# A change to a kernel

A Trainium2 kernel in Tile. Each change is traced through the code before it is run; then its result is given, and at the end why.

## The reference

~~~python
import jax, jax.numpy as jnp
from jax import lax
import numpy as np
D_MODEL = 1024
BATCH = 1
SEQ = 512
DEPTH = 2
DEC_BATCH = 8
DEC_SEQ = 1
PAST_LEN = 4096
PAGE_SIZE = 128
N_MIXERS = 2
N_HGRN = (DEPTH + 1) // 2
N_POOL = DEPTH // 2
HGRN_EXPAND = 128
HGRN_HEADS = D_MODEL // HGRN_EXPAND
HGRN_DK = HGRN_EXPAND
HGRN_DV = D_MODEL // HGRN_HEADS
HGRN_KTOT = HGRN_HEADS * HGRN_DK
HGRN_VTOT = HGRN_HEADS * HGRN_DV
HGRN_CHUNK = 32
POOL_WINDOWS = (2, 4, 8, 16)
POOL_GROUPS = len(POOL_WINDOWS)
POOL_GW = D_MODEL // POOL_GROUPS
POOL_HIST = max(POOL_WINDOWS) - 1
D_FF = 4 * D_MODEL
EPS = 1e-6
kernel_name = "hgrn2_pool_interleaved_decode_step"
def _rmsnorm(x, g):
    xf = x.astype(jnp.float32)
    y = xf * lax.rsqrt(jnp.mean(xf * xf, axis=-1, keepdims=True) + EPS) * g.astype(jnp.float32)
    return y.astype(x.dtype)
def _gated_recurrence(q, k, v, g, s0):
    B, L, H, _ = q.shape
    C = min(HGRN_CHUNK, L)
    n = -(-L // C)
    Lp = n * C
    def chunks(a):
        a = jnp.pad(a, ((0, 0), (0, Lp - L), (0, 0), (0, 0)))
        return a.reshape(B, n, C, H, a.shape[-1]).swapaxes(0, 1)
    causal = jnp.tril(jnp.ones((C, C), dtype=bool))[None, :, :, None, None]
    def step(S, blk):
        qc, kc, vc, gc = blk
        G = jnp.cumsum(gc, axis=1)
        diff = G[:, :, None] - G[:, None, :]
        decay = jnp.exp(jnp.where(causal, diff, -jnp.inf))
        A = jnp.einsum('bthd,bshd,btshd->btsh', qc, kc, decay)
        o = (jnp.einsum('btsh,bshv->bthv', A, vc)
             + jnp.einsum('bthd,bhdv->bthv', qc * jnp.exp(G), S))
        G_last = G[:, -1]
        S = (jnp.exp(G_last)[..., None] * S
             + jnp.einsum('bshd,bshv->bhdv', kc * jnp.exp(G_last[:, None] - G), vc))
        return S, o
    S, o = lax.scan(step, s0, (chunks(q), chunks(k), chunks(v), chunks(g)))
    o = o.swapaxes(0, 1).reshape(B, Lp, H, v.shape[-1])[:, :L]
    return o, S
def _hgrn2(x, s0, norm_g, w_in, lb, onorm_g, w_out):
    B, L, _ = x.shape
    u = _rmsnorm(x, norm_g)
    proj = jnp.einsum('bld,de->ble', u, w_in).astype(jnp.float32)
    q, fz, inp, og = jnp.split(proj, [HGRN_KTOT, 2 * HGRN_KTOT, 2 * HGRN_KTOT + HGRN_VTOT], axis=-1)
    q = jax.nn.silu(q) * (HGRN_DK ** -0.5)
    f = lb + (1.0 - lb) * jax.nn.sigmoid(fz)
    k = 1.0 - f
    logf = jnp.log(f)
    hd = lambda a, d: a.reshape(B, L, HGRN_HEADS, d)
    o, s_new = _gated_recurrence(hd(q, HGRN_DK), hd(k, HGRN_DK), hd(inp, HGRN_DV),
                                 hd(logf, HGRN_DK), s0.astype(jnp.float32))
    o = o * lax.rsqrt(jnp.mean(o * o, axis=-1, keepdims=True) + EPS)
    o = o.reshape(B, L, HGRN_VTOT) * onorm_g.astype(jnp.float32) * jax.nn.sigmoid(og)
    y = jnp.einsum('ble,ed->bld', o.astype(x.dtype), w_out)
    return y, s_new.astype(s0.dtype)
def _pool(x, hist, start, norm_g, w_grp, scale):
    B, L, _ = x.shape
    u = _rmsnorm(x, norm_g)
    ext = jnp.concatenate([hist.astype(jnp.float32), u.astype(jnp.float32)], axis=1)
    cs = jnp.concatenate([jnp.zeros((B, 1, D_MODEL), jnp.float32), jnp.cumsum(ext, axis=1)], axis=1)
    P = POOL_HIST
    pos = start + jnp.arange(L)
    parts = []
    for gi, w in enumerate(POOL_WINDOWS):
        sl = slice(gi * POOL_GW, (gi + 1) * POOL_GW)
        hi = cs[:, P + 1:P + 1 + L, sl]
        lo = cs[:, P + 1 - w:P + 1 - w + L, sl]
        cnt = jnp.minimum(w, pos + 1).astype(jnp.float32)[None, :, None]
        parts.append((hi - lo) / cnt)
    pooled = jnp.concatenate(parts, axis=-1)
    z = (pooled - u.astype(jnp.float32)).reshape(B, L, POOL_GROUPS, POOL_GW)
    y = jnp.einsum('blgc,gcd->blgd', z.astype(x.dtype), w_grp).reshape(B, L, D_MODEL) * scale
    return y.astype(x.dtype), ext[:, -P:].astype(hist.dtype)
def _mlp(x, norm_g, w_up, w_down):
    h = _rmsnorm(x, norm_g)
    a = jnp.square(jax.nn.relu(jnp.einsum('bld,df->blf', h, w_up)))
    return jnp.einsum('blf,fd->bld', a, w_down)
def _trunk(x, s_hgrn, hist_pool, start, lbs, params):
    (hgrn_norm, hgrn_w_in, hgrn_onorm, hgrn_w_out, pool_norm, pool_w, pool_scale,
     mlp_norm, mlp_up, mlp_down, final_norm) = params
    new_h, new_p = [], []
    for layer in range(DEPTH):
        j = layer // N_MIXERS
        if layer % N_MIXERS == 0:
            y, s = _hgrn2(x, s_hgrn[j], hgrn_norm[j], hgrn_w_in[j], lbs[j], hgrn_onorm[j], hgrn_w_out[j])
            new_h.append(s)
        else:
            y, h = _pool(x, hist_pool[j], start, pool_norm[j], pool_w[j], pool_scale[j])
            new_p.append(h)
        x = x + y
        x = x + _mlp(x, mlp_norm[layer], mlp_up[layer], mlp_down[layer])
    return _rmsnorm(x, final_norm), jnp.stack(new_h), jnp.stack(new_p)
def setup_inputs(seed: int = 0) -> dict:
    key = jax.random.key(seed)
    ks = jax.random.split(key, 20)
    nrm = lambda k, shape, s: jax.random.normal(k, shape, jnp.float32) * s
    gain = lambda k, shape: 1.0 + nrm(k, shape, 0.05)
    return {
        "x_prompt": nrm(ks[0], (BATCH, SEQ, D_MODEL), 1.0),
        "x_sample": nrm(ks[1], (DEC_BATCH, DEC_SEQ, D_MODEL), 1.0),
        "state_hgrn": nrm(ks[2], (N_HGRN, DEC_BATCH, HGRN_HEADS, HGRN_DK, HGRN_DV), 0.5),
        "state_pool": nrm(ks[3], (N_POOL, DEC_BATCH, POOL_HIST, D_MODEL), 1.0),
        "hgrn_norm": gain(ks[4], (N_HGRN, D_MODEL)),
        "hgrn_w_in": nrm(ks[5], (N_HGRN, D_MODEL, 2 * HGRN_KTOT + 2 * HGRN_VTOT), D_MODEL ** -0.5),
        "hgrn_lb": nrm(ks[6], (N_HGRN + 1, HGRN_KTOT), 0.1),
        "hgrn_onorm": gain(ks[7], (N_HGRN, HGRN_VTOT)),
        "hgrn_w_out": nrm(ks[8], (N_HGRN, HGRN_VTOT, D_MODEL), HGRN_VTOT ** -0.5),
        "pool_norm": gain(ks[9], (N_POOL, D_MODEL)),
        "pool_w": nrm(ks[10], (N_POOL, POOL_GROUPS, POOL_GW, POOL_GW), POOL_GW ** -0.5),
        "pool_scale": gain(ks[11], (N_POOL, D_MODEL)),
        "mlp_norm": gain(ks[12], (DEPTH, D_MODEL)),
        "mlp_up": nrm(ks[13], (DEPTH, D_MODEL, D_FF), D_MODEL ** -0.5),
        "mlp_down": nrm(ks[14], (DEPTH, D_FF, D_MODEL), D_FF ** -0.5),
        "final_norm": gain(ks[15], (D_MODEL,)),
    }
def reference(x_prompt, x_sample, state_hgrn, state_pool, hgrn_norm, hgrn_w_in, hgrn_lb, hgrn_onorm,
              hgrn_w_out, pool_norm, pool_w, pool_scale, mlp_norm, mlp_up, mlp_down, final_norm):
    lbs = jnp.cumsum(jax.nn.softmax(hgrn_lb.astype(jnp.float32), axis=0), axis=0)[:N_HGRN]
    params = (hgrn_norm, hgrn_w_in, hgrn_onorm, hgrn_w_out, pool_norm, pool_w, pool_scale,
              mlp_norm, mlp_up, mlp_down, final_norm)
    b = x_prompt.shape[0]
    s0 = jnp.zeros((N_HGRN, b, HGRN_HEADS, HGRN_DK, HGRN_DV), state_hgrn.dtype)
    h0 = jnp.zeros((N_POOL, b, POOL_HIST, D_MODEL), state_pool.dtype)
    y_prompt, hgrn_p, pool_p = _trunk(x_prompt, s0, h0, 0, lbs, params)
    y_sample, hgrn_s, pool_s = _trunk(x_sample, state_hgrn, state_pool, PAST_LEN, lbs, params)
    return (y_prompt, y_sample, hgrn_p, hgrn_s, pool_p, pool_s)
_drawn_inputs = setup_inputs
def setup_inputs(seed=0):
    import zlib
    import numpy as np
    out = dict(_drawn_inputs(seed))
    spreads = {}
    factors = {}
    for name, (base, spread) in spreads.items():
        noise = np.random.default_rng([zlib.crc32(name.encode()), seed]).standard_normal(out[name].shape)
        drawn = base * np.exp(spread * noise) if base else spread * noise
        out[name] = __import__('jax').numpy.asarray(drawn.astype(out[name].dtype))
    for name, factor in factors.items():
        out[name] = (out[name] * factor).astype(out[name].dtype)
    return out
~~~

## The kernel

This version passes the check below. Parts that the changes do not touch are left out, as marked.

~~~python
from contextlib import ExitStack
import numpy as np
import concourse.bass as bass
import concourse.tile as tile
from concourse import mybir
F32 = mybir.dt.float32
F32R = mybir.dt.float32r
U8 = mybir.dt.uint8
AF = mybir.ActivationFunctionType
ALU = mybir.AluOpType
PSUM = bass.MemoryType.PSUM
P = 128
D = 1024
NT = D // P
L = 512
NB = 8
T = L + NB
HT = T // 2
H = 8
NJ = L // P
NS = NB + 1
FF = 4096
NF = FF // P
G = 8
GATED = 5
AGAIN = 3
SOON = 3
SUMS = 2
SLOTS = 24
EXTRA = 2
DEPTH = 2
FIRST_STEPS = (6, 2, 1, 1, 2, 3, 2, 2)
STEPS, NEXT_STEPS, LAST_STEPS = (6, 2, 2, 2, 2, 2, 3, 2), (5, 2, 1, 1, 2, 2, 3, 2), (3, 2, 2, 1, 1, 1, 2, 1)
SAMPLE, LAST_SAMPLE = (4, 4, 4, 1, 1), (5, 2, 3, 0, 1)
STATE = (7, 4)
EARLY = 2
WARM = 14
HIST = 15
EPS = 1e-6
QS = float(P) ** -0.5
WINS = (2, 4, 8, 16)
V_HN, V_LB0, V_LB1, V_ON, V_PN, V_PS, V_M0, V_M1, V_FN = (8 * i for i in range(9))
K_ID = 0
K_INV = K_ID + P
K_END = K_INV + 4 * 16
LEVELS = (1, 4, 16)
M_LEV = {b: 384 * i for i, b in enumerate(LEVELS)}
M_END = 384 * 3
def _constants():
# ... lines 50 to 55 left out
    for b in LEVELS:
# ... lines 57 to 62 left out
        m[:, M_LEV[b]:M_LEV[b] + 384] = np.concatenate([one, one], 1)
    return n, m
def _order():
    mlp0 = 4 * H + NT
    n = 2 * G * (NF // G)
    pool = mlp0 + n
    mlp1 = pool + 2
    down = pool - NT
    out = [(i, True) for i in range(down + 2)]
    out += [(pool + c, None) for c in range(2)]
    out += [(i, True) for i in range(down + 2, pool)]
    out += [(i, True) for i in range(down, down + AGAIN)]
    out += [(mlp1 + m, False) for m in range(G)]
    out += [(mlp1 + G + m, True) for m in range(SOON)]
    out += [(mlp1 + m, True) for m in range(G)]
    out += [(i, True) for i in range(mlp1 + G + SOON, mlp1 + n)]
    return out
class _Mix:
    def __init__(self):
        self.now = 0
        self.sides = []
        self.running = False
    def spawn(self, steps, delay=0):
        self.sides.append([self.now + delay, steps])
        if not self.running:
            self._run()
    def tick(self):
        self.now += 1
        self._run()
    def _run(self):
        self.running = True
        for side in list(self.sides):
            while side[0] <= self.now:
                try:
                    side[0] = self.now + next(side[1])
                except StopIteration:
                    self.sides.remove(side)
                    break
        self.running = False
    def drain(self):
        while self.sides:
            self.tick()
def _kernel(ctx, tc, wall, xT, vec, kst, msk, s0, hist, y_o, sp_o, ss_o, pp_o, ps_o):
    nc = tc.nc
    ctx.enter_context(tc.manual_schedule(engines={mybir.EngineType.PE}))
    cp = ctx.enter_context(tc.tile_pool(name="const", bufs=1))
    rp = ctx.enter_context(tc.tile_pool(name="raw", bufs=3))
    sp = ctx.enter_context(tc.tile_pool(name="slots", bufs=SLOTS))
    pa = ctx.enter_context(tc.tile_pool(name="pa", bufs=2, space=PSUM))
    pr = ctx.enter_context(tc.tile_pool(name="pr", bufs=4, space=PSUM))
    mix = _Mix()
    taken = [0]
    extra = []
    lent = []
    def slot(shape, name):
        if extra and name in ("wh", "wl"):
            lent.append(extra.pop()(shape, F32R, name="wx", bufs=EXTRA))
            return lent[-1]
        taken[0] += 1
        assert taken[0] <= SLOTS, (name, taken)
        return sp.tile(shape, F32R, name=name, tag="s", bufs=SLOTS)
    def give(n):
        taken[0] -= n
    def free(w):
        if len(w) == 1:
            whole_w.remove(w[0])
            return
        for t in w:
            i = next((i for i, e in enumerate(lent) if e is t), None)
            if i is None:
                give(1)
            else:
                lent.pop(i)
                extra.append(mp.tile)
    def pair(name):
        t = slot([P, 2, T], name)
        return t[:, 0, :], t[:, 1, :]
    order = _order()
    raw, ahead, halved = [], [], [0]
    whole_w = []
    depth = [DEPTH]
    def load():
        if order:
            i, parts = order.pop(0)
            if parts is None:
                w = pp.tile([P, NT, P], F32, name="poolw", bufs=2)
                pool_w.append(w)
            else:
                w = rp.tile([P, NT, P], F32, name="w")
                raw.append((w, parts))
            nc.sync.dma_start(w, wall[i].rearrange("p (k m) -> p k m", m=P))
    pool_w = []
    def split():
        w, parts = raw.pop(0)
        if not parts:
            whole_w.append(w)
            ahead.append((w,))
            return
        wh, wl = slot([P, NT, P], "wh"), slot([P, NT, P], "wl")
        ks = slice(0, NT // 2), slice(NT // 2, NT)
        def low(wait):
            for k in ks:
                yield wait
                nc.vector.tensor_tensor(wl[:, k], w[:, k], wh[:, k], op=ALU.subtract)
            halved[0] -= 1
        halved[0] += 1
        for k in ks:
            nc.scalar.copy(wh[:, k], w[:, k])
        mix.spawn(low(1 if 16 < mix.now < 230 else 0))
        ahead.append((wh, wl))
    def top_up():
        while raw and len(ahead) < depth[0] and (taken[0] + 2 <= SLOTS + len(extra) or not raw[0][1]):
            split()
        while order and len(raw) < 2 and len(raw) + halved[0] + len(whole_w) < 3:
            load()
    def weights():
        while not ahead:
            split()
        got = ahead.pop(0)
        top_up()
        return got
    def tick():
        top_up()
        mix.tick()
    vt = cp.tile([P, 72], F32, name="vt")
    kt = cp.tile([P, K_END], F32, name="kt")
    x = cp.tile([P, NT, T], F32, name="x")
# ... lines 190 to 195 left out
    mean_w = cp.tile([P, P], F32, name="mean_w")
    nc.vector.memset(mean_w, 1.0 / D)
    head_w = cp.tile([P, P], F32, name="head_w")
    nc.vector.memset(head_w, 1.0 / P)
    eps_t = cp.tile([P, 1], F32, name="eps_t")
    nc.vector.memset(eps_t, EPS)
    lb = cp.tile([P, 8], F32, name="lb")
    lb1 = cp.tile([P, 8], F32, name="lb1")
    nlb1 = cp.tile([P, 8], F32, name="nlb1")
    lmax = cp.tile([P, 8], F32, name="lmax")
    le = cp.tile([P, 2, 8], F32, name="le")
    lsum = cp.tile([P, 8], F32, name="lsum")
# ... lines 208 to 216 left out
    nc.vector.tensor_scalar(nlb1, lb1, -1.0, None, op0=ALU.mult)
    split()
    def halves(t):
        return t.rearrange("p (h n) -> p h n", h=2)
    def span(h):
        return slice(0, T) if h is None else slice(h * HT, (h + 1) * HT)
    def wide(t, h):
        return halves(t) if h is None else t[:, span(h)]
    def mm3(out, lhs, rhs, first, last):
        for n, (a, b) in enumerate(((0, 0), (0, 1), (1, 0))):
            for o, r in zip(out, rhs):
                nc.tensor.matmul(o, lhs[a], r[b], start=first and n == 0, stop=last and n == 2)
    def product(w, u, h=None):
        if h is None:
            acc = pa.tile([P, 2, 512], F32, name="acc")
            out, hs, step = [acc[:, 0, :HT], acc[:, 1, :HT]], (0, 1), 2
        else:
            acc = pr.tile([P, 512], F32, name="pr")
            out, hs, step = [acc[:, :HT]], (h,), 4
        for k in range(NT):
            if len(w) == 1:
                nc.tensor.matmul(out[0], w[0][:, k, :], u[k], start=k == 0, stop=k == NT - 1)
            else:
                mm3(out, [p[:, k, :] for p in w], [[p[:, span(i)] for p in u[k]] for i in hs], k == 0, k == NT - 1)
            if (k + 1) % step == 0:
                tick()
        return acc[:, :, :HT] if h is None else acc[:, :HT]
    def use(u, h=None):
        w = weights()
        acc = product(w, u, h)
        free(w)
        return acc
    def split_norm(u, i, g, h=None):
        gc = vt[:, g + i:g + i + 1]
        s = span(h)
        nc.scalar.activation(u[0][:, s], x[:, i, s], AF.Identity, scale=gc)
        nc.vector.scalar_tensor_tensor(u[1][:, s], x[:, i, s], gc, u[0][:, s], op0=ALU.mult, op1=ALU.subtract)
    def squares(state, pool, i, h=None, apart=False):
        s = span(h)
        if "sum" not in state:
            state["sum"] = pool.tile([P, T], F32, name="sqs", bufs=SUMS)
# ... lines 258 to 260 left out
        sq = state["sum"] if new else pool.tile([P, T], F32, name="sq", bufs=2)
# ... lines 262 to 265 left out
            nc.vector.tensor_tensor(state["sum"][:, s], state["sum"][:, s], sq[:, s], op=ALU.add)
    def rstd(r, state, pool, hs=(0, 1)):
        for h in hs:
            s = span(h)
            ps = pr.tile([P, 512], F32, name="pr")
            last = state.pop("last", None)
            nc.tensor.matmul(ps[:, :HT], mean_w, state["sum"][:, s], start=True, stop=last is None)
            if last is not None:
                nc.tensor.matmul(ps[:, :HT], mean_w, last[:, s], start=False, stop=True)
            t = pool.tile([P, HT], F32, name="Y" if pool is hp else "rs", bufs=6 if pool is hp else 2)
            nc.scalar.activation(t, ps[:, :HT], AF.Sqrt, bias=eps_t)
            nc.vector.reciprocal(r[:, s], t)
        yield 0
    hctx = ExitStack()
    hp = hctx.enter_context(tc.tile_pool(name="h", bufs=1))
    warm = hp.tile([P, NJ, P], F32, name="oT")[:, 0, :]
    nc.gpsimd.memset(warm, 0.0)
    ps = pr.tile([P, 512], F32, name="pr")
# ... lines 284 to 286 left out
    held.enter_context(tc.manual_schedule(engines={mybir.EngineType.PE, mybir.EngineType.DVE, mybir.EngineType.Activation}))
# ... lines 288 to 292 left out
    for i, (n, b) in enumerate((("og", 1), ("z", 3), ("z", 3), ("sg", 2), ("sg", 2), ("f", 1), ("k", 1), ("gs", 1))):
        t = hp.tile([P, T], F32, name=n, bufs=b)
# ... lines 295 to 302 left out
    mt = hp.tile([P, M_END], U8, name="mt")
    nc.sync.dma_start(kt, kst)
    for c in range(0, M_END, 384):
        mf = hp.tile([P, 384], F32, name="W", bufs=2)
        nc.sync.dma_start(mf, msk[:, c:c + 384])
        nc.gpsimd.tensor_copy(mt[:, c:c + 384], mf)
    v8 = cp.tile([P, H, NB], F32, name="v8")
    osm, gs8, og8, sq8 = (hp.tile([P, H, NS], F32, name=n) for n in ("osm", "gs8", "og8", "sq8"))
    A = hp.tile([P, NJ, P], F32, name="A")
    nc.gpsimd.memset(A, 0.0)
    half_w = hp.tile([P, NJ], F32, name="half_w")
    nc.gpsimd.memset(half_w, -0.5)
    ones = hp.tile([P, 1], F32, name="ones")
# ... lines 316 to 318 left out
    r1 = hp.tile([P, T], F32, name="r1")
    first = []
    def project():
        acc = first.pop(0) if first else [use(uin)]
        z = hp.tile([P, T], F32, name="z", bufs=3)
        for h, a in zip((None,) if len(acc) == 1 else (0, 1), acc):
            nc.vector.tensor_tensor(wide(z, h), a, wide(r1, h), op=ALU.mult)
        return z
    def gate_key(h, c):
        fz = early_z.pop(0) if early_z else project()
        sg = hp.tile([P, T], F32, name="sg", bufs=2)
        nc.scalar.activation(sg, fz, AF.Sigmoid)
        f = hp.tile([P, T], F32, name="f")
        nc.vector.tensor_scalar(f, sg, lb1[:, h:h + 1], lb[:, h:h + 1], op0=ALU.mult, op1=ALU.add)
        k = hp.tile([P, T], F32, name="k")
        nc.scalar.activation(k, sg, AF.Identity, scale=nlb1[:, h:h + 1], bias=lb1[:, h:h + 1])
        c.update(f=f, k=k, Y=[k], R=[f])
    def decay_keys(c):
        for b in LEVELS:
            n = L // b
            R = c["R"][-1]
            R2 = hp.tile([P, n // 2], F32, name=f"R{2 * b}")
            R4 = hp.tile([P, n // 4], F32, name=f"R{4 * b}", bufs=2)
            Y2 = hp.tile([P, L], F32, name="Y", bufs=6)
# ... lines 343 to 349 left out
        R = c["R"][-1]
        Y2 = hp.tile([P, L], F32, name="Y", bufs=6)
        decay(Y2, c["Y"][-1], R, 64, 0)
        c["Y"].append(Y2)
        c["R128"] = hp.tile([P, NJ], F32, name="R128", bufs=2)
        nc.vector.tensor_tensor(c["R128"], R[:, 0::2], R[:, 1::2], op=ALU.mult)
    def runs(t, b, s=2):
        return t[:, :L].rearrange("p (k s b) -> p k s b", s=s, b=b)
    def times(out, a, R):
        nc.vector.tensor_tensor(out, a, R.unsqueeze(len(out.shape) - 1).broadcast_to(out.shape), op=ALU.mult)
    def decay(out, X, R, b, side):
        a, o = runs(X, b), runs(out, b)
        times(o[:, :, side, :], a[:, :, side, :], R[:, 1 - side:L // b:2])
        if X is not out:
            nc.scalar.copy(o[:, :, 1 - side, :], a[:, :, 1 - side, :])
    def query(c):
        qz = early_z.pop(0) if early_z else project()
        qg = hp.tile([P, T], F32, name="sg", bufs=2)
        nc.scalar.activation(qg, qz, AF.Sigmoid)
        q = c["q"] = hp.tile([P, 1 + T], F32, name="q", bufs=2)
        nc.gpsimd.memset(q[:, 0:1], 0.0)
        nc.vector.scalar_tensor_tensor(q[:, 1:], qz, QS, qg, op0=ALU.mult, op1=ALU.mult)
        c["X"], c["W"] = [q], []
        moving(c, 0)
    def moving(c, lev):
        b = LEVELS[lev]
        n = L // b
        R = c["R"][lev][:, :n].rearrange("p (k s) -> p k s", s=4)
        X = runs(c["X"][-1], b, 4)
        W = hp.tile([P, n // 4, 6, b], F32, name="W", bufs=2)
        X4 = hp.tile([P, L], F32, name="X", bufs=4)
# ... lines 381 to 389 left out
    def level(c, lev):
        b = LEVELS[lev]
        Y = c["Y"][lev]
# ... lines 393 to 396 left out
        for jj in range(2):
            ps = pr.tile([P, 512], F32, name="pr")
# ... lines 399 to 411 left out
    def recurrence(h, c):
# ... lines 413 to 418 left out
        X128 = hp.tile([P, L], F32, name="X", bufs=4)
# ... lines 420 to 426 left out
        vps = pr.tile([P, NJ, P], F32, name="pr")
        for j in range(NJ):
            nc.tensor.transpose(vps[:, j, :], v[:, j * P:(j + 1) * P], ident)
        vT = hp.tile([P, NJ, P], F32, name="vT")
        nc.scalar.copy(vT, vps)
        kps = pr.tile([P, NJ, P], F32, name="pr")
        for j in range(NJ):
            nc.tensor.transpose(kps[:, j, :], c["Y"][-1][:, j * P:(j + 1) * P], ident)
        kT = hp.tile([P, NJ, P], F32, name="kT")
        nc.scalar.copy(kT, kps)
        yield d[4]
        ups = pr.tile([P, NJ, P], F32, name="pr")
        for j in range(NJ):
            nc.tensor.matmul(ups[:, j, :], kT[:, j, :], vT[:, j, :], start=True, stop=True)
        S = hp.tile([P, NJ, P], F32, name="S")
# ... lines 442 to 445 left out
        ps = pr.tile([P, 512], F32, name="pr")
        X, Y = c["X"][3], c["Y"][3]
# ... lines 448 to 451 left out
        ops = pr.tile([P, NJ, P], F32, name="pr")
# ... lines 453 to 456 left out
        late_ps = pr.tile([P, 512], F32, name="pr")
        nc.tensor.matmul(late_ps[:, 0:1], S[:, NJ - 1, :], c["q"][:, L:L + 1], start=True, stop=True)
        ss = hp.tile([P, NJ], F32, name="ss", bufs=2)
        oT = hp.tile([P, NJ, P], F32, name="oT")
        for j in range(NJ):
            nc.scalar.activation(oT[:, j, :], ops[:, j, :], AF.Square, accum_out=ss[:, j:j + 1])
        ms = hp.tile([P, NJ], F32, name="ms", bufs=2)
        nc.gpsimd.tensor_scalar(ms, ss, 1.0 / P, EPS, op0=ALU.mult, op1=ALU.add)
        rs = hp.tile([P, NJ], F32, name="rs4", bufs=2)
# ... lines 466 to 474 left out
        ps = pr.tile([P, NJ, P], F32, name="pr")
        for j in range(NJ):
            nc.tensor.transpose(ps[:, j, :], oT[:, j, :], ident)
        o = hp.tile([P, L], F32, name="o", bufs=2)
# ... lines 479 to 481 left out
    def samples(h, c):
        NH = NB // 2
        d = LAST_SAMPLE if h == H - 1 else SAMPLE
        st = [hp.tile([P, NH, P + 1], F32, name="st", bufs=2) for _ in range(2)]
# ... lines 486 to 488 left out
        fkq = hp.tile([P, 4, NB], F32, name="fkq")
# ... lines 490 to 494 left out
        ps = pr.tile([P, 512], F32, name="pr")
        nc.tensor.transpose(ps[:3 * NB, :P], fkq[:, 1:4, :].rearrange("p n b -> p (n b)"), ident)
        nc.tensor.matmul(ps[:3 * NB, P:P + 1], fkq[:, 0:3, :].rearrange("p n b -> p (n b)"), ones, start=True, stop=True)
        rows = hp.tile([3 * NB, P + 1], F32, name="rows")
# ... lines 499 to 503 left out
        for a in range(2):
            t = hp.tile([P, NH, P + 1], F32, name="bc", bufs=2)
# ... lines 506 to 522 left out
    def new_states():
        NH = NB // 2
        for h in range(H):
            for a in range(2):
                b = slice(a * NH, (a + 1) * NH)
                st = sn.tile([P, NH, P], F32, name="st", bufs=2)
                nc.sync.dma_start(st, s0[:, h, b])
                tf, tk = (sn.tile([P, NH, P], F32, name="bc", bufs=4) for _ in range(2))
                for n, t in ((1, tf), (2, tk)):
                    nc.sync.dma_start(t, drs[h][n * NB + a * NH:n * NB + (a + 1) * NH, :P].unsqueeze(0).broadcast_to([P, NH, P]))
                yield STATE[0]
                nc.gpsimd.tensor_tensor(st, st, tf, op=ALU.mult)
                nc.gpsimd.tensor_tensor(tk, tk, v8[:, h, b].unsqueeze(2).broadcast_to([P, NH, P]), op=ALU.mult)
                nc.gpsimd.tensor_tensor(st, st, tk, op=ALU.add)
                yield STATE[1]
                nc.sync.dma_start(ss_o[:, h, b], st)
        states.clear()
    def late():
# ... lines 541 to 543 left out
        ps = pr.tile([P, 512], F32, name="pr")
        nc.tensor.matmul(ps[:n, 0:1], sq8.rearrange("p h n -> p (h n)"), head_w[:, 0:1], start=True, stop=True)
        nr = hp.tile([n, 1], F32, name="nr")
# ... lines 547 to 549 left out
        nd = hp.tile([n, n], F32, name="nd")
        nc.vector.tensor_scalar(nd, ident[:n, :n], nr, float(P), op0=ALU.mult, op1=ALU.mult)
        nps = pr.tile([P, H, NS], F32, name="pr")
# ... lines 553 to 556 left out
    def late_out(hs):
        hs = [h for h in hs if normed and on[h] and h not in whole]
        whole.update(hs)
        for h in hs:
            nc.vector.tensor_tensor(og8[:, h, :], og8[:, h, :], gs8[:, h, :], op=ALU.mult)
        for h in hs:
            nc.scalar.copy(on[h][0][:, L - 1:], og8[:, h, :])
        for h in hs:
            nc.vector.tensor_tensor(on[h][1][:, L - 1:], og8[:, h, :], on[h][0][:, L - 1:], op=ALU.subtract)
    def gate(h):
        gz = project()
        gs = hp.tile([P, T], F32, name="gs")
        nc.scalar.activation(gs, gz, AF.Sigmoid)
        def rest():
            yield 1
            nc.vector.tensor_scalar(gs8[:, h, :], gs[:, L - 1:], vt[:, V_ON + h:V_ON + h + 1], None, op0=ALU.mult)
            gates[h] = gs
            gated(h)
        mix.spawn(rest())
    def gated(h):
        if h in gates and h in outs:
            mix.spawn(output(h))
    def output(h):
        og = hp.tile([P, T], F32, name="og")
        s = slice(0, L - 1)
        nc.vector.scalar_tensor_tensor(og[:, s], outs[h][:, 1:], vt[:, V_ON + h:V_ON + h + 1], gates[h][:, s], op0=ALU.mult, op1=ALU.mult)
        on[h] = pair("on")
        nc.scalar.copy(on[h][0][:, s], og[:, s])
        yield 1
        nc.vector.tensor_tensor(on[h][1][:, s], og[:, s], on[h][0][:, s], op=ALU.subtract)
        late_out([h])
    means = [pr.tile([P, 512], F32, name="pr") for _ in range(2)]
    def mean(i):
        for h in range(2):
            nc.tensor.matmul(means[h][:, :HT], mean_w, parts[i][:, span(h)], start=i == 1, stop=i == NT - 1)
    def means_in():
        for i in range(1, NT - 2, 2):
            mean(i)
            yield 1
        mean(NT - 1)
        for h in range(2):
            t = hp.tile([P, HT], F32, name="Y", bufs=6)
            nc.scalar.activation(t, means[h][:, :HT], AF.Sqrt, bias=eps_t)
            nc.vector.reciprocal(r1[:, span(h)], t)
    mix.spawn(means_in(), 5)
    first = [[use(uin)], [use(uin)]]
    w = weights()
    first.append([product(w, uin, h) for h in range(2)])
# ... lines 605 to 626 left out
    np_ = ctx.enter_context(tc.tile_pool(name="norm", bufs=1))
    def new_r():
        return np_.tile([P, T], F32, name="r2", bufs=2)
# ... lines 630 to 647 left out
    mp = ctx.enter_context(tc.tile_pool(name="m", bufs=2))
    extra += [mp.tile] * EXTRA
    sctx, steady = ExitStack(), ExitStack()
    sn = sctx.enter_context(tc.tile_pool(name="states", bufs=1))
    states = [True]
    mix.spawn(new_states(), 8)
    steady.enter_context(tc.manual_schedule(engines={mybir.EngineType.SP}))
    def mlp(u, r, after, full, apart=None, before_last=None):
        for g in range(NF // G):
            if g == NF // G - 1 and before_last:
                before_last()
            assert not (apart and g == 1) or parted
            a = []
            def up_part(m, h):
                acc = use(apart if g == 0 and apart and h == 0 else u, h)
                def rest():
                    s = span(h)
                    if len(a) == m:
                        a.append(pair("a"))
                    t = mp.tile([P, T], F32, name="t")
                    nc.vector.scalar_tensor_tensor(wide(t, h), acc, 0.0, wide(r, h), op0=ALU.max, op1=ALU.mult)
                    nc.scalar.activation(t[:, s], t[:, s], AF.Square)
                    nc.scalar.copy(a[m][0][:, s], t[:, s])
                    nc.vector.tensor_tensor(a[m][1][:, s], t[:, s], a[m][0][:, s], op=ALU.subtract)
                return rest
            def down_part(m, w, h):
                acc = product(w, a, h)
                xs = wide(x[:, m, :], h)
                nc.vector.tensor_tensor(xs, xs, acc, op=ALU.add)
            soon = []
            if g == 0 and apart:
                for h in range(2):
# ... lines 680 to 686 left out
                    for m in range(SOON if h == 0 else 0):
                        soon.append(weights())
                        down_part(m, soon[m], 0)
            else:
                for m in range(G):
                    up_part(m, None)()
            last = g == NF // G - 1
            if last:
                give(NT)
            for m in range(full if last else NT):
                w = soon[m] if m < len(soon) else weights()
                down_part(m, w, 1 if m < len(soon) else None)
                free(w)
                if last:
                    after(m, None)
            if last:
                kept = {}
                for m in range(full, NT):
                    w = weights()
# ... lines 706 to 712 left out
                for m in [*range(AGAIN, NT), *range(full, AGAIN)]:
                    w = kept[m] if m in kept else weights()
                    down_part(m, w, 1)
                    free(w)
                    after(m, 1)
                    if m == NT - 1:
                        depth[0] = DEPTH
            give(G)
    E = HIST + HT
    ht = rp.tile([P, NT, HIST, NB], F32, name="w")
    nc.sync.dma_start(ht, hist)
    hsum = cp.tile([P, NT, NB], F32, name="hsum")
    pp = pe = ph = u32 = None
    def open_pool():
        nonlocal pp, pe, ph, u32
        assert not states
        steady.close()
        sctx.close()
        pp = ctx.enter_context(tc.tile_pool(name="pool", bufs=1))
        pe = pp.tile([P, NT, HIST + T], F32, name="pe")
        nc.gpsimd.memset(pe[:, :, :HIST], 0.0)
        ph = pp.tile([P, NT, NB], F32, name="ph")
        u32 = pp.tile([P, NT, HT], F32, name="u32")
    for gi, w in enumerate(WINS):
        nc.vector.reduce_sum(hsum[:, 2 * gi:2 * gi + 2], ht[:, 2 * gi:2 * gi + 2, HIST - w + 1:, :].rearrange("p t j b -> p t b j"), axis=mybir.AxisListType.X)
    r_p = new_r()
    state_p, state_m, state_f = {}, {}, {}
    u1, zs = [None] * NT, {}
    def unpooled(i, h):
        z = zs[i, h] = pp.tile([P, HT + NB], F32, name="zp", bufs=4)
        nc.scalar.activation(z[:, :HT], x[:, i, span(h)], AF.Identity, scale=vt[:, V_PN + i:V_PN + i + 1])
        if h == 1:
            nc.scalar.copy(z[:, HT:], hsum[:, i, :])
    def mapped(gi, h):
        n = HT + NB * h
        acc = pa.tile([P, 2, 512], F32, name="acc")
# ... lines 749 to 758 left out
    def windows(gi, h, n):
# ... lines 760 to 765 left out
        hi = E if h == 0 else HIST + L - HT
        s, d, b = pg, 1, HIST - (w - 1)
        while d < w:
            b += d
            s2 = pp.tile([P, 2, E], F32, name="s", bufs=3)
# ... lines 771 to 774 left out
        t = pp.tile([P, 2, 16], F32, name="few", bufs=2)
# ... lines 776 to 789 left out
    def pool_states():
        n = HIST + NB
        tok = pp.tile([P, NT, n], F32, name="tok")
        nc.gpsimd.tensor_tensor(tok, x[:, :, L - HIST:], r_p[:, L - HIST:].unsqueeze(1).broadcast_to([P, NT, n]), op=ALU.mult)
        nc.gpsimd.tensor_tensor(tok, tok, vt[:, V_PN:V_PN + NT].unsqueeze(2).broadcast_to([P, NT, n]), op=ALU.mult)
        nc.sync.dma_start(pp_o, tok[:, :, :HIST])
        nc.sync.dma_start(ps_o[:, :, :HIST - 1, :], hist[:, :, 1:, :])
        nc.sync.dma_start(ps_o[:, :, HIST - 1, :], tok[:, :, HIST:])
    def pool_half(h):
        yield from rstd(r_p, state_p, np_, (h,))
        if h == 1:
            pool_states()
        for n, gi in enumerate((0, 1, 2, 3) if h == 0 else (2, 3, 0, 1)):
            yield 1 if n == 0 else 2
            windows(gi, h, n)
        if h == 0:
            r_m.append(new_r())
        else:
            mix.spawn(first_half(), 4)
        mix.spawn(rstd(r_m[0], state_m, np_, (h,)), 8 if h == 0 else 14)
    def first_half():
        for i in range(NT):
            nc.scalar.copy(u1[i][0][:, span(0)], u32[:, i, :])
            nc.vector.tensor_tensor(u1[i][1][:, span(0)], u32[:, i, :], u1[i][0][:, span(0)], op=ALU.subtract)
            yield 2
        parted.append(True)
    parted = []
    done = [set(), set()]
    def after_mlp0(m, h):
        squares(state_p, np_, m, h)
        unpooled(m, h)
        done[h].add(m)
        if m ^ 1 in done[h]:
            mix.spawn(mapped(m // 2, h), 4)
        if len(done[h]) == NT:
            mix.spawn(pool_half(h), 3)
    r_m = []
    mlp(u, r, after_mlp0, 0, before_last=open_pool)
    r_f = new_r()
    def final(h):
        yield from rstd(r_f, state_f, np_, (h,))
        for i in range(NT):
            if h == 0:
                yield 1
            y = pe[:, i, h * HT:(h + 1) * HT]
            engine = nc.gpsimd if h == 1 and i % 3 == 2 else nc.vector
            engine.tensor_tensor(y, y, r_f[:, span(h)], op=ALU.mult)
            if i % 2:
                nc.sync.dma_start(y_o[:, i - 1:i + 1, span(h)], pe[:, i - 1:i + 1, h * HT:(h + 1) * HT])
    def after_mlp1(m, h):
        squares(state_f, np_, m, h, apart=h == 1 and m == NT - 1)
        s = span(h)
        nc.scalar.activation(pe[:, m, s], x[:, m, s], AF.Identity, scale=vt[:, V_FN + m:V_FN + m + 1])
        if m == NT - 1:
            mix.spawn(final(h), 3 if h == 0 else 0)
    mlp(u1, r_m[0], after_mlp1, AGAIN, [u32[:, i, :] for i in range(NT)])
    mix.drain()
def _chunks(w_in, w_out, up, down, pool):
    out = []
    def cols(w, c):
        return w[:, c * P:(c + 1) * P].reshape(-1, P, P).transpose(1, 0, 2)
    for h in range(H):
        for part in (1, 0, 2):
            out.append(cols(w_in, part * H + h))
        if h < GATED:
            out.append(cols(w_in, 3 * H + h))
    for h in range(GATED, H):
        out.append(cols(w_in, 3 * H + h))
    for m in range(NT):
        out.append(cols(w_out, m))
    for layer in range(2):
        for g in range(NF // G):
            for m in range(G):
                out.append(cols(up[layer], g * G + m))
            for m in range(NT):
                out.append(cols(down[layer][g * G * P:(g + 1) * G * P], m))
        if layer == 0:
            t = pool.reshape(4, 2, P, 2, P).transpose(0, 3, 1, 2, 4).reshape(2, 8, P, P)
            out += [c.transpose(1, 0, 2) for c in t]
    return np.stack([c.reshape(P, D) for c in out])
def _columns(v):
    return np.asarray(v).reshape(-1, NT, P).transpose(2, 0, 1).reshape(P, -1)
def kernel(x_prompt, x_sample, state_hgrn, state_pool, hgrn_norm, hgrn_w_in, hgrn_lb, hgrn_onorm,
# ... lines 873 to 896 left out
    args = [nc.dram_tensor(n, v.shape, mybir.dt.from_np(v.dtype), kind="ExternalInput").ap() for n, v in ins.items()]
    args += [nc.dram_tensor(n, s, F32, kind="ExternalOutput").ap() for n, s in outs.items()]
# ... lines 899 to 905 left out
    pp = got["pp_o"].transpose(2, 1, 0).reshape(1, 1, HIST, D)
# ... lines 907 to 909 left out
~~~

## The check

Each version is built for the chip and then run in the instruction-level simulator with its race detector on. The run must end, and the outputs must be finite and agree with the reference within bounds. A version can fail by a data race, a semaphore race, a deadlock, NaN or inf, wrong values, a read of memory that it has not written, or a refusal by the build. The simulator fills memory that was never written with NaN and refuses most reads of bytes that still belong to an earlier tile. Tile gives a tile its slot at its first write; tiles of one tag take their slots in the order in which the code first writes them, while other ready work may be reordered; a deadlock over slots is found when the kernel is built. The race detector takes semaphore waits and drains, with what follows from them, as order. Queue order serves between TensorE's matmuls and transposes, except in the row-tile case below; on another engine it does not order a compute instruction's write after an earlier compute instruction's read, whatever the distance. It also counts as data races, when nothing orders them, two engines on one PSUM bank and 32-partition quadrant, reads included; two matmuls from different row tiles of one tiling mode into one bank and quadrant; and two Pool instructions in which different Q7 cores both read or both write the same 16 partitions, the cores being counted from each operand's start partition. A wait on an engine's compute instruction covers its earlier compute instructions. Most reads of SBUF or PSUM bytes last written under another tensor's name are refused, padding included.

## Change 1, to the kernel above

~~~diff
--- before.py
+++ after.py
@@ -28,6 +28,8 @@
 SUMS = 2
 SLOTS = 24
 EXTRA = 2
+FAST = (2, 3), (1, 2, 3)
+PAIR = 2
 DEPTH = 2
 FIRST_STEPS = (6, 2, 1, 1, 2, 3, 2, 2)
 STEPS, NEXT_STEPS, LAST_STEPS = (6, 2, 2, 2, 2, 2, 3, 2), (5, 2, 1, 1, 2, 2, 3, 2), (3, 2, 2, 1, 1, 1, 2, 1)
@@ -68,14 +70,20 @@
     pool = mlp0 + n
     mlp1 = pool + 2
     down = pool - NT
-    out = [(i, True) for i in range(down + 2)]
+    def kind(i):
+        for first, fast in zip((mlp0, mlp1), FAST):
+            g, m = divmod(i - first, 2 * G)
+            if g in fast and i < first + n and m < G:
+                return PAIR
+        return True
+    out = [(i, kind(i)) for i in range(down + 5)]
     out += [(pool + c, None) for c in range(2)]
-    out += [(i, True) for i in range(down + 2, pool)]
+    out += [(i, True) for i in range(down + 5, pool)]
     out += [(i, True) for i in range(down, down + AGAIN)]
     out += [(mlp1 + m, False) for m in range(G)]
     out += [(mlp1 + G + m, True) for m in range(SOON)]
     out += [(mlp1 + m, True) for m in range(G)]
-    out += [(i, True) for i in range(mlp1 + G + SOON, mlp1 + n)]
+    out += [(i, kind(i)) for i in range(mlp1 + G + SOON, mlp1 + n)]
     return out
 class _Mix:
     def __init__(self):
@@ -115,7 +123,7 @@
     extra = []
     lent = []
     def slot(shape, name):
-        if extra and name in ("wh", "wl"):
+        if extra and name in ("wh", "wl", "wp"):
             lent.append(extra.pop()(shape, F32R, name="wx", bufs=EXTRA))
             return lent[-1]
         taken[0] += 1
@@ -123,9 +131,11 @@
         return sp.tile(shape, F32R, name=name, tag="s", bufs=SLOTS)
     def give(n):
         taken[0] -= n
+    def unsplit(w):
+        return any(e is w[0] for e in whole_w)
     def free(w):
-        if len(w) == 1:
-            whole_w.remove(w[0])
+        if unsplit(w):
+            whole_w.pop(next(i for i, e in enumerate(whole_w) if e is w[0]))
             return
         for t in w:
             i = next((i for i, e in enumerate(lent) if e is t), None)
@@ -170,14 +180,66 @@
             nc.scalar.copy(wh[:, k], w[:, k])
         mix.spawn(low(1 if 16 < mix.now < 230 else 0))
         ahead.append((wh, wl))
+    making = []
+    reserved = [0]
+    held_w = [0]
+    def pair_parts():
+        (w1, _), (w2, _) = raw.pop(0), raw.pop(0)
+        held_w[0] += 2
+        k = slice(0, NT // 2), slice(NT // 2, NT)
+        a11, a12, a21, a22 = w1[:, k[0]], w1[:, k[1]], w2[:, k[0]], w2[:, k[1]]
+        def put(t):
+            w = slot([P, NT, P], "wp")
+            nc.scalar.copy(w[:, k[0]], t)
+            nc.vector.tensor_tensor(w[:, k[1]], t, w[:, k[0]], op=ALU.subtract)
+            ahead.append((w,))
+        put(a11)
+        yield
+        s1 = mp.tile([P, NT // 2, P], F32, name="ws")
+        nc.vector.tensor_tensor(s1, a21, a22, op=ALU.add)
+        put(s1)
+        yield
+        s2 = mp.tile([P, NT // 2, P], F32, name="ws")
+        nc.vector.tensor_tensor(s2, s1, a11, op=ALU.subtract)
+        put(s2)
+        yield
+        put(a12)
+        yield
+        nc.vector.tensor_tensor(a21, a11, a21, op=ALU.subtract)
+        put(a21)
+        yield
+        nc.vector.tensor_tensor(s2, a12, s2, op=ALU.subtract)
+        put(s2)
+        held_w[0] -= 1
+        yield
+        put(a22)
+        held_w[0] -= 1
+    def ready():
+        return sum(1 if len(w) == 2 or unsplit(w) else 0.25 for w in ahead)
     def top_up():
-        while raw and len(ahead) < depth[0] and (taken[0] + 2 <= SLOTS + len(extra) or not raw[0][1]):
-            split()
-        while order and len(raw) < 2 and len(raw) + halved[0] + len(whole_w) < 3:
-            load()
+        while True:
+            room = SLOTS + len(extra) - taken[0] - reserved[0]
+            if making:
+                if room < 1:
+                    break
+                if next(making[0], making) is making:
+                    making.clear()
+            elif raw and raw[0][1] == PAIR and len(raw) > 1:
+                making.append(pair_parts())
+            elif raw and raw[0][1] != PAIR and ready() < depth[0] and (room >= 2 or not raw[0][1]):
+                split()
+            elif order and len(raw) < 2 and len(raw) + halved[0] + len(whole_w) + held_w[0] < 3:
+                load()
+            else:
+                break
     def weights():
         while not ahead:
-            split()
+            if making or not raw or raw[0][1] == PAIR:
+                n = len(ahead) + len(raw) + len(order)
+                top_up()
+                assert ahead or len(ahead) + len(raw) + len(order) < n, (taken, reserved, held_w)
+            else:
+                split()
         got = ahead.pop(0)
         top_up()
         return got
@@ -222,10 +284,10 @@
         return slice(0, T) if h is None else slice(h * HT, (h + 1) * HT)
     def wide(t, h):
         return halves(t) if h is None else t[:, span(h)]
-    def mm3(out, lhs, rhs, first, last):
+    def mm3(out, lhs, rhs, first, last, more=False):
         for n, (a, b) in enumerate(((0, 0), (0, 1), (1, 0))):
             for o, r in zip(out, rhs):
-                nc.tensor.matmul(o, lhs[a], r[b], start=first and n == 0, stop=last and n == 2)
+                nc.tensor.matmul(o, lhs[a], r[b], start=first and n == 0, stop=last and n == 2, skip_group_check=more)
     def product(w, u, h=None):
         if h is None:
             acc = pa.tile([P, 2, 512], F32, name="acc")
@@ -241,6 +303,12 @@
             if (k + 1) % step == 0:
                 tick()
         return acc[:, :, :HT] if h is None else acc[:, :HT]
+    def quarter(out, u, start):
+        w, = weights()
+        for k in range(NT // 2):
+            mm3([out], [w[:, k, :], w[:, NT // 2 + k, :]], [u[k]], start and k == 0, k == NT // 2 - 1, not start)
+        free((w,))
+        tick()
     def use(u, h=None):
         w = weights()
         acc = product(w, u, h)
@@ -527,7 +595,7 @@
                 b = slice(a * NH, (a + 1) * NH)
                 st = sn.tile([P, NH, P], F32, name="st", bufs=2)
                 nc.sync.dma_start(st, s0[:, h, b])
-                tf, tk = (sn.tile([P, NH, P], F32, name="bc", bufs=4) for _ in range(2))
+                tf, tk = (sn.tile([P, NH, P], F32, name="bc", bufs=2) for _ in range(2))
                 for n, t in ((1, tf), (2, tk)):
                     nc.sync.dma_start(t, drs[h][n * NB + a * NH:n * NB + (a + 1) * NH, :P].unsqueeze(0).broadcast_to([P, NH, P]))
                 yield STATE[0]
@@ -652,10 +720,45 @@
     states = [True]
     mix.spawn(new_states(), 8)
     steady.enter_context(tc.manual_schedule(engines={mybir.EngineType.SP}))
-    def mlp(u, r, after, full, apart=None, before_last=None):
+    def sums(ts, u, step):
+        def put(t, f):
+            tp = pair_pool[0].tile([P, 2, HT], F32R, name=f"T{t}{len(ts[t])}")
+            nc.scalar.copy(tp[:, 0, :], f)
+            nc.vector.tensor_tensor(tp[:, 1, :], f, tp[:, 0, :], op=ALU.subtract)
+            ts[t].append((tp[:, 0, :], tp[:, 1, :]))
+        def whole_part(k, h, name):
+            f = pair_pool[0].tile([P, HT], F32, name=name)
+            nc.vector.tensor_tensor(f, *(p[:, span(h)] for p in u[k]), op=ALU.add)
+            return f
+        for j in range(NT // 2):
+            b12, f = whole_part(j, 1, "b12"), whole_part(j, 0, "b11")
+            nc.vector.tensor_tensor(f, b12, f, op=ALU.subtract)
+            put(0, f)
+            yield step
+            b22 = whole_part(j + NT // 2, 1, "b22")
+            nc.vector.tensor_tensor(f, b22, f, op=ALU.subtract)
+            put(1, f)
+            yield step
+            nc.vector.tensor_tensor(b12, b22, b12, op=ALU.subtract)
+            put(2, b12)
+            yield step
+            b21 = whole_part(j + NT // 2, 0, "b22")
+            nc.vector.tensor_tensor(b21, b21, f, op=ALU.subtract)
+            put(3, b21)
+            yield step
+    pair_pool = []
+    pctx = ExitStack()
+    def open_pairs():
+        pair_pool.append(pctx.enter_context(tc.tile_pool(name="pairs", bufs=1)))
+    def close_pairs():
+        pair_pool.clear()
+        pctx.close()
+    def mlp(u, r, after, full, fast, apart=None, between=None):
+        ts = [[] for _ in range(4)]
         for g in range(NF // G):
-            if g == NF // G - 1 and before_last:
-                before_last()
+            if g == fast[0] - 1 and not apart:
+                open_pairs()
+                mix.spawn(sums(ts, u, 2), 8)
             assert not (apart and g == 1) or parted
             a = []
             def up_part(m, h):
@@ -674,8 +777,47 @@
                 acc = product(w, a, h)
                 xs = wide(x[:, m, :], h)
                 nc.vector.tensor_tensor(xs, xs, acc, op=ALU.add)
+            def fast_part(m):
+                c1 = pa.tile([P, 2, 512], F32, name="acc")[:, 0, :HT]
+                c2, c3 = (pr.tile([P, 512], F32, name="pr")[:, :HT] for _ in range(2))
+                b11, b21, b22 = ([[p[:, span(h)] for p in u[k]] for k in ks] for ks, h in ((range(NT // 2), 0), (range(NT // 2, NT), 0), (range(NT // 2, NT), 1)))
+                for _ in range(2):
+                    a.append(pair("a"))
+                    reserved[0] -= 1
+                ta = [mp.tile([P, T], F32, name="t") for _ in range(2)]
+                def kept(c):
+                    t = mp.tile([P, HT], F32, name="R", bufs=3)
+                    nc.scalar.copy(t, c)
+                    return t
+                def done(i, h, c, other=None):
+                    s = span(h)
+                    t = ta[i][:, s]
+                    if other is not None:
+                        nc.vector.tensor_tensor(t, c, other, op=ALU.add)
+                    nc.vector.scalar_tensor_tensor(t, c if other is None else t, 0.0, r[:, s], op0=ALU.max, op1=ALU.mult)
+                    nc.scalar.activation(t, t, AF.Square)
+                    nc.scalar.copy(a[m + i][0][:, s], t)
+                    nc.vector.tensor_tensor(a[m + i][1][:, s], t, a[m + i][0][:, s], op=ALU.subtract)
+                quarter(c1, b11, True)
+                p1 = kept(c1)
+                quarter(c2, ts[0], True)
+                p5 = kept(c2)
+                quarter(c1, ts[1], False)
+                u2 = kept(c1)
+                quarter(c3, b21, True)
+                done(0, 0, c3, p1)
+                quarter(c1, ts[2], False)
+                done(1, 1, c1, p5)
+                quarter(c2, b22, False)
+                done(0, 1, c2, u2)
+                quarter(c1, ts[3], False)
+                done(1, 0, c1)
             soon = []
-            if g == 0 and apart:
+            if g in fast:
+                assert len(ts[3]) == NT // 2
+                for m in range(0, G, 2):
+                    fast_part(m)
+            elif g == 0 and apart:
                 for h in range(2):
                     rest = None
                     for m in range(G):
@@ -692,7 +834,13 @@
                     up_part(m, None)()
             last = g == NF // G - 1
             if last:
+                close_pairs()
                 give(NT)
+                between()
+            if g == 0 and apart:
+                close_pool()
+                open_pairs()
+                mix.spawn(sums(ts, u, 1), 2)
             for m in range(full if last else NT):
                 w = soon[m] if m < len(soon) else weights()
                 down_part(m, w, 1 if m < len(soon) else None)
@@ -718,21 +866,33 @@
                     if m == NT - 1:
                         depth[0] = DEPTH
             give(G)
+            if g + 1 in fast:
+                reserved[0] = G
     E = HIST + HT
     ht = rp.tile([P, NT, HIST, NB], F32, name="w")
     nc.sync.dma_start(ht, hist)
     hsum = cp.tile([P, NT, NB], F32, name="hsum")
     pp = pe = ph = u32 = None
+    octx = ExitStack()
     def open_pool():
         nonlocal pp, pe, ph, u32
         assert not states
         steady.close()
         sctx.close()
-        pp = ctx.enter_context(tc.tile_pool(name="pool", bufs=1))
+        pp = octx.enter_context(tc.tile_pool(name="pool", bufs=1))
         pe = pp.tile([P, NT, HIST + T], F32, name="pe")
         nc.gpsimd.memset(pe[:, :, :HIST], 0.0)
         ph = pp.tile([P, NT, NB], F32, name="ph")
         u32 = pp.tile([P, NT, HT], F32, name="u32")
+        for i in range(NT):
+            first_u.append(u32[:, i, :])
+    def close_pool():
+        assert parted
+        octx.close()
+    def open_end():
+        nonlocal pe
+        pe = ctx.enter_context(tc.tile_pool(name="end", bufs=1)).tile([P, NT, T], F32, name="y")
+    first_u = []
     for gi, w in enumerate(WINS):
         nc.vector.reduce_sum(hsum[:, 2 * gi:2 * gi + 2], ht[:, 2 * gi:2 * gi + 2, HIST - w + 1:, :].rearrange("p t j b -> p t b j"), axis=mybir.AxisListType.X)
     r_p = new_r()
@@ -824,7 +984,7 @@
         if len(done[h]) == NT:
             mix.spawn(pool_half(h), 3)
     r_m = []
-    mlp(u, r, after_mlp0, 0, before_last=open_pool)
+    mlp(u, r, after_mlp0, 0, FAST[0], between=open_pool)
     r_f = new_r()
     def final(h):
         yield from rstd(r_f, state_f, np_, (h,))
@@ -842,7 +1002,7 @@
         nc.scalar.activation(pe[:, m, s], x[:, m, s], AF.Identity, scale=vt[:, V_FN + m:V_FN + m + 1])
         if m == NT - 1:
             mix.spawn(final(h), 3 if h == 0 else 0)
-    mlp(u1, r_m[0], after_mlp1, AGAIN, [u32[:, i, :] for i in range(NT)])
+    mlp(u1, r_m[0], after_mlp1, AGAIN, FAST[1], first_u, open_end)
     mix.drain()
 def _chunks(w_in, w_out, up, down, pool):
     out = []
~~~

### Trace

1. The diff, hunk by hunk.
 - `FAST`, `PAIR` and `kind`: up-projection chunks of groups 2,3 (first MLP) and 1,2,3 (second) are tagged `PAIR`. The two pool weights move from after `down + 2` to after `down + 5`.
 - `slot`, `unsplit`, `free`: tag "wx" also serves "wp", and whole weights are told by identity.
 - `pair_parts`, `ready`, `top_up`, `weights`: one raw pair becomes seven "wp" tiles. New tag "ws" in `mp`.
 - `mm3`, `quarter`: four K-tiles of three matmuls each, with an optional start without clearing.
 - `new_states`: "bc" goes from 4 to 2 buffers.
 - `sums`, `open_pairs`, `close_pairs`: pool "pairs", 16 T tiles plus b11, b12, b22.
 - `fast_part`: one `acc`, two `pr`, three "R", two "t", two "a".
 - `close_pool`, `open_end`: pool "pool" closes after the up phase of group 0 of the second MLP, and `pe` is remade as [P, 8, 520].

2. Is the algebra right? Put order gives a11, S1=a21+a22, S2=S1−a11, a12, S3=a11−a21, S4=a12−S2, a22. `sums` gives T1=b12−b11, T2=b22−T1, T3=b22−b12, and `ts[3]`=b21−T2.
 - c1=a11·b11=P1, kept. c2=S1·T1=P5, kept. c1+=S2·T2 gives U2, kept. c3=a12·b21, plus p1, is C11 (`done(0, 0, c3, p1)`).
 - c1+=S3·T3, plus p5, is C22. c2+=S4·b22, plus u2, is C12. c1+=a22·(b21−T2) is C21.
 - The weights leave `ahead` in that same order. All four results are right.

3. In-place updates: `a21` is overwritten by a11−a21 after S1 has read it, and a22 sits in the other half of w2. `s2` is overwritten after its put. The b21 tile takes tag "b22" only after the T3 line has read b22. Tile tracks these dependencies.

4. PSUM. `acc` takes 2×2 banks and `pr` 4, eight in all, unchanged. c1, c2 and c3 are whole-bank tiles with 260 columns. A later `quarter(c1, ..., False)` has no start; the Trainium skill's PSUM page says such a matmul adds where has_written is set, and that engine reads leave the bits alone. No other start enters those banks while the tile lives. Can the matmul overrun the ACT or DVE read of c1? It writes the same tile, so Tile orders it behind `kept` or `done`. Every DVE line takes one PSUM input, the other being "R" in SBUF.

5. Slot accounting. Steady state in group 2: u 8, reserved or "a" 8, leaving 8 plus 2 extra for weights. `room` is at least 1 before each `next`, and each of the seven sections makes one put. `reserved[0] = G` follows `give(G)`, and four `fast_part` calls lower it by 2 each, to 0. During group 1's down phase "a" is still counted, so quarters fill at most 10; after the give, 16 taken plus 8 reserved still fits 24. When `ahead` is empty, room is far above 1, so the assert does not trip.
 The extras: a tile returns to `extra` in `free`, after its matmuls are emitted. A later write therefore waits only on earlier code, and no cycle appears.

6. Raw slots, 3 of them. `held_w` starts at 2. It drops after the sixth put, when w1's last read is emitted, and again after a22. Load allows raw+halved+whole+held below 3, so at most three are live. A lone PAIR falls through to `load`, so the loop advances.

7. "t" has 2 buffers for ta[0], ta[1]; "R" has 3 for p1, p5, u2. First writes follow code order, and each next part waits on completed reads. In `new_states`, the next tf is loaded after the store of the previous state, which itself needs the Pool operations that read tf and tk. SP in code order does not cycle with 2 "bc" buffers.

8. Timing in ticks. Does `assert not states` hold? `new_states` needs 8+16·11=184. Groups 0,1 give 128, group 2 gives 28+32=60, and the up part of group 3 gives 28, so 216 at `open_pool`. It holds.
 First-MLP `sums`: delay 8, fifteen steps of 2, last put at 38 of 64 ticks. Second: delay 2, last put at 17, while group 0's down phase has 3·2+5·4=26. `assert len(ts[3]) == NT // 2` holds in both.
 Is `parted` set at `close_pool`? `pool_half(1)` starts at 3, its last window comes at 10, `first_half` starts at 14 and appends at 30. Group 0's up phase has 16+6+16=38 ticks. It is set, as far as the printed lines go.

9. Could a pool weight load meet `pp = None`? Before `between`, `ahead` holds at most two split down weights (`ready() < depth[0]`) and raw two more, four pops. The fifth pop is still an ordinary chunk, so the pool weights come after `open_pool`. They load around the pops for m=1 or 2, and `mapped` is emitted 4 ticks after m=1, so the list is filled.

10. Pool nesting: "pairs" opens above "states" and closes before `sctx.close()`. "pool" closes before the second "pairs", which closes before "end". LIFO order holds. `pe` is read by `after_mlp1` only after `open_end`; `final` reads bytes `after_mlp1` wrote there. `first_u` is filled before the second call evaluates `apart`.

11. Space is tight. In bytes per partition: const about 19,500 with x, slots 99,840, raw 12,288, norm 14,592, and `mp` 8,192+4,160+4,096+3,168=19,616, together about 165,800.
 With states 8,192 and pairs 16·2,080+3·1,056=36,448: about 210,500. The limit is about 208 KiB. With the old four "bc" it would be 214,600, so that reduction is what makes it fit.
 With "pool": pe 17,120, ph 256, u32 8,320, zp 4,352, s 6,624, few 256, tok 736, poolw 8,192=45,856, about 211,700. That leaves some 1,100 for unseen tiles; lines in `windows` and `mapped` are left out, so this total cannot be closed fully.

12. Operands: "wp" and T tiles are F32R like the existing halves, so matmul operands match. Pool takes no new PSUM operand. `skip_group_check` is set on the matmuls that resume a group.

13. Weighing: no printed line gives a race, stale read or wrong sum. The riskiest new access is the resumed accumulation on c1, closed by the bits left set and Tile's dependency on `kept` and `done`. The remaining risk is a build refusal for space in the "pool" phase. The forecast is a pass.

Verdict before the run: it passes the check (chance of passing: 77 in 100).

### Result

The version passed the check. It also gave the right result on a Trainium2 chip.

## Why change 1 passed

A near version gave wrong values:

~~~text
output 0 (1, 512, 1024): relative error 4.441e-01 (under 2e-2 is asked for); farthest at (0, 307, 986): 2.1239874362945557 for -0.5534465909004211
output 1 (8, 1, 1024): relative error 5.018e-01 (under 2e-2 is asked for); farthest at (6, 0, 680): -0.9029809832572937 for 1.082460880279541
output 2 (1, 1, 8, 128, 128): relative error 3.533e-06 (under 2e-2 is asked for); farthest at (0, 0, 7, 17, 38): -0.8680101037025452 for -0.8680192828178406
output 3 (1, 8, 8, 128, 128): relative error 1.154e-06 (under 2e-2 is asked for); farthest at (0, 2, 2, 83, 114): 0.11329197883605957 for 0.11328480392694473
[cut]
~~~

From that version to this one (the hunks that bear on the fault; 3 others are left out):

~~~diff
--- before.py
+++ after.py
@@ -721,33 +721,29 @@
     mix.spawn(new_states(), 8)
     steady.enter_context(tc.manual_schedule(engines={mybir.EngineType.SP}))
-    def sums(ts, gain, step):
-        lo, hi = span(0), span(1)
+    def sums(ts, u, step):
+        def put(t, f):
+            tp = pair_pool[0].tile([P, 2, HT], F32R, name=f"T{t}{len(ts[t])}")
+            nc.scalar.copy(tp[:, 0, :], f)
+            nc.vector.tensor_tensor(tp[:, 1, :], f, tp[:, 0, :], op=ALU.subtract)
+            ts[t].append((tp[:, 0, :], tp[:, 1, :]))
+        def whole_part(k, h, name):
+            f = pair_pool[0].tile([P, HT], F32, name=name)
+            nc.vector.tensor_tensor(f, *(p[:, span(h)] for p in u[k]), op=ALU.add)
+            return f
         for j in range(NT // 2):
-            g1, g2 = (vt[:, gain + i:gain + i + 1] for i in (j, j + NT // 2))
-            x1, x2 = x[:, j, :], x[:, j + NT // 2, :]
-            def put(t, f, sign=1.0):
-                tp = pair_pool[0].tile([P, 2, HT], F32R, name=f"T{t}{j}")
-                nc.scalar.activation(tp[:, 0, :], f, AF.Identity, scale=sign)
-                nc.vector.scalar_tensor_tensor(tp[:, 1, :], f, sign, tp[:, 0, :], op0=ALU.mult, op1=ALU.subtract)
-                ts[t].append((tp[:, 0, :], tp[:, 1, :]))
-            def part():
-                return pair_pool[0].tile([P, HT], F32, name="tf", bufs=3)
-            t1 = part()
-            nc.scalar.activation(t1, x1[:, hi], AF.Identity, scale=g1)
-            nc.vector.scalar_tensor_tensor(t1, x1[:, lo], g1, t1, op0=ALU.mult, op1=ALU.subtract)
-            put(0, t1, -1.0)
+            b12, f = whole_part(j, 1, "b12"), whole_part(j, 0, "b11")
+            nc.vector.tensor_tensor(f, b12, f, op=ALU.subtract)
+            put(0, f)
             yield step
-            t2 = part()
-            nc.vector.scalar_tensor_tensor(t2, x2[:, hi], g2, t1, op0=ALU.mult, op1=ALU.add)
-            put(1, t2)
+            b22 = whole_part(j + NT // 2, 1, "b22")
+            nc.vector.tensor_tensor(f, b22, f, op=ALU.subtract)
+            put(1, f)
             yield step
-            t3 = part()
-            nc.scalar.activation(t3, x1[:, hi], AF.Identity, scale=g1)
-            nc.vector.scalar_tensor_tensor(t3, x2[:, hi], g2, t3, op0=ALU.mult, op1=ALU.subtract)
-            put(2, t3)
+            nc.vector.tensor_tensor(b12, b22, b12, op=ALU.subtract)
+            put(2, b12)
             yield step
-            t4 = part()
-            nc.vector.scalar_tensor_tensor(t4, x2[:, lo], g2, t2, op0=ALU.mult, op1=ALU.subtract)
-            put(3, t4)
+            b21 = whole_part(j + NT // 2, 0, "b22")
+            nc.vector.tensor_tensor(b21, b21, f, op=ALU.subtract)
+            put(3, b21)
             yield step
     pair_pool = []
@@ -758,10 +754,10 @@
         pair_pool.clear()
         pctx.close()
-    def mlp(u, r, after, full, gain, fast, apart=None, between=None):
+    def mlp(u, r, after, full, fast, apart=None, between=None):
         ts = [[] for _ in range(4)]
         for g in range(NF // G):
             if g == fast[0] - 1 and not apart:
                 open_pairs()
-                mix.spawn(sums(ts, gain, 2), 8)
+                mix.spawn(sums(ts, u, 2), 8)
             assert not (apart and g == 1) or parted
             a = []
@@ -846,5 +841,5 @@
                 close_pool()
                 open_pairs()
-                mix.spawn(sums(ts, gain, 1), 2)
+                mix.spawn(sums(ts, u, 1), 2)
             for m in range(full if last else NT):
                 w = soon[m] if m < len(soon) else weights()
~~~

The place most easily broken is the source of the `sums` tiles. The quarter products mix `T0` to `T3` with `u` directly, so all must describe the same MLP input.

`down_part` rewrites the residual in place: `nc.vector.tensor_tensor(xs, xs, acc, op=ALU.add)`. In the first MLP `sums` starts at `g == fast[0] - 1`, group 1, after group 0 has added its output to all eight tiles of `x`. In the second it runs inside group 0's down phase. This version reads `u[k]` through `whole_part`; those halves stay unwritten until `give(NT)`, after the last `fast_part`.

The near version forms its sums from `x1, x2 = x[:, j, :], x[:, j + NT // 2, :]` with the gain. Its algebra yields the same four combinations, but of an already updated `x`, while `b11`, `b21` and `b22` still come from `u`. The products then fail to cancel.

The message fits: outputs 0 and 1 are off by 0.44 and 0.50, while outputs 2 and 3, the recurrence states, which depend on neither MLP, agree. It names no line; the hunks leave no other change of values. The deciding rule comes from the code: an input saved before an in-place update is not recoverable from the updated tensor. Tile orders the accesses as written, so no race is reported.

The trace in hindsight. One detail of step 4 is inexact: not every DVE line pairs a PSUM input with "R"; the last call, `done(1, 0, c1)`, pairs `c1` with `r`, and other lines read no PSUM. No line reads two PSUM inputs, so its conclusion holds. Step 2 decided the values: the seven products and four sums are correct, recounted. It did not ask whether the source of the sums is overwritten by `down_part`, the one risk the near version exposes; here `whole_part` reads `u`, so the conclusion stands.

The recounts hold: 184 against 216 ticks, last puts at 38 and 17, `parted` at 30 of 38, and about 210,500 and 211,700 bytes of about 212,800.

Steps 8, 9 and 11 lean on left-out lines of `mlp`, `windows` and `mapped`. The pass settles their doubts: the pools fit, the asserts hold and the pool weights arrive after `open_pool`.

To carry over. When a change computes operands later than the originals they are combined with, check that their source has not been updated in place in between, as the residual `x` is by each group's `down_part`.
